# A change to a kernel

A Trainium2 kernel in Tile. Each change is traced through the code before it is run; then its result is given, and at the end why.

## The inputs

From the reference program:

~~~python
D_MODEL = 1024
BATCH = 1
SEQ = 512
DEPTH = 2
N_MEM = 256
NORM_EPS = 1e-6
NEG_INF = -1e30
ATTN_BLOCK = 128
LRU_WIDTH = 1024
LRU_BLOCKS = 16
LRU_BLOCK_DIM = LRU_WIDTH // LRU_BLOCKS
CONV_WIDTH = 4
LRU_C = 8.0
LRU_A_MIN = 0.9
LRU_A_MAX = 0.999
DIL_GROUPS = ((128, 1), (512, 4), (2048, 16))
DIL_HEADS = 4
DIL_HEAD_DIM = 128
DIL_WIDTH = DIL_HEADS * DIL_HEAD_DIM
DIL_QKV = len(DIL_GROUPS) * DIL_WIDTH
MEM_HEADS = 4
MEM_HEAD_DIM = 64
MEM_WIDTH = MEM_HEADS * MEM_HEAD_DIM
NSA_HEADS = 16
NSA_KV_GROUPS = 2
NSA_HEADS_PER_GROUP = NSA_HEADS // NSA_KV_GROUPS
NSA_HEAD_DIM = 64
NSA_WIDTH = NSA_HEADS * NSA_HEAD_DIM
NSA_KV = NSA_KV_GROUPS * NSA_HEAD_DIM
CMP_BLOCK = 32
CMP_STRIDE = 16
SLC_BLOCK = 64
SLC_TOP_N = 8
WIN_SIZE = 512
PHI_HIDDEN = 256
SEL_FORCE = 1e6
N_EVEN = (DEPTH + 1) // 2
N_ODD = DEPTH // 2
HAWK_IN_SPLITS = (LRU_WIDTH, LRU_WIDTH, DIL_QKV, DIL_QKV, DIL_QKV, DIL_WIDTH, MEM_WIDTH, MEM_WIDTH)
HAWK_IN = sum(HAWK_IN_SPLITS)
MEM_LEN = 256
def setup_inputs(seed=0):
    out = dict(first_inputs(seed))
    for name, value in second_inputs(seed + 1).items():
        if name != "x":
            out[name + "_2"] = value
    return out
def setup_inputs(seed=0):
    import zlib
    import numpy as np
    out = dict(_drawn_inputs(seed))
    spreads = {}
    factors = {'hawk_norm': 5.693,
     'hawk_gate_a_b': 8.0,
     'hawk_gate_x_b': 8.0,
     'hawk_mem_norm': 8.0,
     'nsa_norm': 7.273,
     'nsa_pe_k': 8.0,
     'nsa_pe_v': 2.949,
     'nsa_mem_norm': 8.0,
     'mem_2': 3.609,
     'lambda_q1_2': 4.649,
     'lambda_k1_2': 4.924,
     'lambda_q2_2': 8.0,
     'lambda_k2_2': 6.804,
     'diff_subln_g_2': 38.924,
     'w_mem_kv_2': 3.529,
     'w_br_mem_2': 3.528,
     'router_bias_2': 6.895}
    for name, (base, spread) in spreads.items():
        noise = np.random.default_rng([zlib.crc32(name.encode()), seed]).standard_normal(out[name].shape)
        drawn = base * np.exp(spread * noise) if base else spread * noise
        out[name] = __import__('jax').numpy.asarray(drawn.astype(out[name].dtype))
    for name, factor in factors.items():
        out[name] = (out[name] * factor).astype(out[name].dtype)
    return out
~~~

## The kernel

This version passes the check below. Parts that the changes do not touch are left out, as marked.

~~~python
import math
from contextlib import ExitStack, contextmanager
import concourse.bass as bass
import concourse.tile as tile
from concourse import mybir
from concourse.masks import make_identity
F32 = mybir.dt.float32
F32R = mybir.dt.float32r
BF16 = mybir.dt.bfloat16
I32 = mybir.dt.int32
AF = mybir.ActivationFunctionType
OP = mybir.AluOpType
AX = mybir.AxisListType
PSUM = bass.MemoryType.PSUM
DRAM = bass.MemoryType.DRAM
P = 128
T = 512
D = 1024
# ... lines 19 to 26 left out
    0.0007498941849917173, 0.000562341301701963, 0.0004216965171508491, 0.0003162277571391314,
    0.00023713737027719617, 0.00017782794020604342, 0.0001333521504420787]
ALPHA = 4.0 ** 0.25
N_OV = 7
RAW = 6, 2
ORDER = (0, 2, 1, 2, 0, 2, 2, 1, 2, 0, 2, 1)
SLOTS = (16 + N_OV) * P
T2 = (29, 27, 45, 22)
def slopes(n):
    return [float(2.0 ** (-8.0 * (i + 1) / n)) for i in range(n)]
class K:
    def __init__(self, tc, I, es):
        self.tc, self.nc, self.I = tc, tc.nc, I
        pool = lambda name, bufs=1, **kw: es.enter_context(tc.tile_pool(name=name, bufs=bufs, **kw))
        self.cp = pool("const")
        self.wp = pool("work")
# ... lines 43 to 46 left out
    def phase(self, name, t2, e=0, r=0, pj=3, ps=2, pt=2, po=1):
        old = getattr(self, "ph", None), getattr(self, "pp", None), getattr(self, "bufs", None)
        self.bufs = {"t2": t2, "e": e, "r": r, "pj": pj, "ps": ps, "pt": pt, "po": po}
        with self.tc.tile_pool(name=name, bufs=1) as self.ph:
            with self.tc.tile_pool(name=name + "p", bufs=1, space=PSUM) as self.pp:
                yield
        self.ph, self.pp, self.bufs = old
    def t2(self, dt=F32, name="t"):
        return self.ph.tile([P, 512], dt, name=name, tag="t2", bufs=self.bufs["t2"])
    def rt(self, name="r", dt=F32):
        return self.ph.tile([P, 512], dt, name=name, tag="r", bufs=self.bufs["r"])
    def et(self, name="e"):
        return self.ph.tile([P, 1280], F32, name=name, tag="e", bufs=self.bufs["e"])
    def xt(self):
        t = self.wp.tile([P, 2, 512], F32R, name="x", tag="xt", bufs=8)
        return t[:, 0], t[:, 1]
    def x2(self):
        return [self.t2(F32, "x") for _ in range(2)]
    def small(self, shape, dt=F32, name="s", bufs=3):
        return self.ph.tile([P] + list(shape), dt, name=name, tag=name, bufs=bufs)
    def pj(self, name="pj"):
        return self.pp.tile([P, 512], F32, name=name, tag="pj", bufs=self.bufs["pj"])
    def ps(self, name="ps"):
        return self.pp.tile([P, 512], F32, name=name, tag="ps", bufs=self.bufs["ps"])
    def pt(self, name="pt"):
        return self.pp.tile([P, 512], F32, name=name, tag="pt", bufs=self.bufs["pt"])
    def po(self, name="po"):
        return self.pp.tile([P, 512], F32, name=name, tag="po", bufs=self.bufs["po"])
    def hi(self, out, src, scale=1.0, bias=None):
        if bias is not None or not isinstance(scale, float):
            self.nc.scalar.activation(out, src, AF.Identity, bias=0.0 if bias is None else bias, scale=scale)
        elif scale == 1.0:
            self.nc.scalar.copy(out, src)
        else:
            self.nc.scalar.activation(out, src, AF.Copy, scale=scale)
    def lo(self, out, src, h, scale=1.0):
        if isinstance(scale, float) and scale == 1.0:
            self.nc.vector.tensor_tensor(out, src, h.bitcast(F32), op=OP.subtract)
        else:
            self.nc.vector.scalar_tensor_tensor(out, src, scale, h.bitcast(F32), op0=OP.mult, op1=OP.subtract)
    def split(self, src, scale=1.0, name="y"):
        h, l = self.t2(F32R, name + "h"), self.t2(F32R, name + "l")
        n = src.shape[-1]
        self.hi(h[:, :n], src, scale)
        self.lo(l[:, :n], src, h[:, :n], scale)
        return h, l
    def chunk(self, pieces, kt=4):
        raw = self.wp.tile([P, 4, 256], F32, name="wr", tag="wr", bufs=4)
        wh = self.wp.tile([P, 4, 256], F32R, name="wh", tag="wh", bufs=3)
        wl = self.wp.tile([P, 4, 256], F32R, name="wl", tag="wl", bufs=3)
        c = 0
        for ap in pieces:
            n = ap.shape[1]
# ... lines 100 to 102 left out
        ins = self.nc.vector.tensor_tensor(wl[:, :kt, :c], raw[:, :kt, :c], wh[:, :kt, :c].bitcast(F32), op=OP.subtract)
        if self.later:
            with self.tc.issue_after(ins.ins):
# ... lines 106 to 118 left out
        mm(ps, a[0], b[0], start=first, stop=False)
        mm(ps, a[0], b[1], start=False, stop=False)
        mm(ps, a[1], b[0], start=False, stop=last)
    def fm(self, w, x, n=512, cols=2):
        for j in range(cols):
# ... lines 124 to 127 left out
            yield ps
    def tm(self, w, x, tok, ps):
        n = ps.shape[-1]
        for k in range(len(w)):
            self.mm3(ps, [tok(v) for v in x[k]], [v[:, :n] for v in w[k]], k == 0, k == len(w) - 1)
    def rsqrt(self, y, v, n):
        nc = self.nc
        t = self.small([16], name="rs")[:, :n]
        nc.vector.tensor_scalar(t.bitcast(I32), v.bitcast(I32), 1, None, op0=OP.logical_shift_right)
        nc.vector.tensor_scalar(y.bitcast(I32), t.bitcast(I32), -1.0, float(0x5F3759DF), op0=OP.mult, op1=OP.add)
        for _ in range(3):
# ... lines 139 to 145 left out
    def rms(self, x, eps=1e-6):
        nc = self.nc
        s = self.small([5], name="rms")
# ... lines 149 to 151 left out
        nc.vector.tensor_scalar(s[:, 2:3], s[:, 2:3], 1.0 / D, eps, op0=OP.mult, op1=OP.add)
# ... lines 153 to 155 left out
    def transpose_split(self, xs, g=None, pair=None, b=None):
        nc = self.nc
        pair = pair or self.xt
        out = []
        n = P * len(xs)
        for k in range(8):
            ps = self.pt()
            for i, x in enumerate(xs):
                nc.tensor.transpose(ps[:, i * P:(i + 1) * P], x[k // 4][:, k % 4 * P:(k % 4 + 1) * P], self.ident)
            h, l = pair()
            self.hi(h[:, :n], ps[:, :n], 1.0 if g is None else g[:, k:k + 1], None if b is None else b[:, k:k + 1])
            if b is None:
                self.lo(l[:, :n], ps[:, :n], h[:, :n], 1.0 if g is None else g[:, k:k + 1])
            else:
                t = self.t2(F32, "xb")
                nc.vector.tensor_scalar(t, ps, g[:, k:k + 1], b[:, k:k + 1], op0=OP.mult, op1=OP.add)
                self.lo(l[:, :n], t, h[:, :n])
            out.append((h[:, :n], l[:, :n]))
        return out
    def load_x(self, src, i):
        x = self.x2()
        for h in range(2):
            self.nc.sync.dma_start(x[h], src[i * P:(i + 1) * P, h * 512:(h + 1) * 512])
        return x
    def constants(self):
        nc, I, cp = self.nc, self.I, self.cp
        self.ident = cp.tile([P, P], F32, name="ident")
# ... lines 183 to 189 left out
        self.vec = {}
        for r in rows:
            src = self.ph.tile([P, P], F32, name=f"vrow{len(self.vec)}")
# ... lines 193 to 206 left out
    def distances(self, causal):
# ... lines 208 to 213 left out
        nc.gpsimd.affine_select(t, t, pattern=[[-1, 896]], compare_op=OP.is_ge, fill=BIG if causal else 1e3 * BIG,
                                base=384, channel_multiplier=1)
        return t
    def mk(self, name="mk", dt=F32):
        return self.wp.tile([P, 512], dt, name=name, tag="mk", bufs=6)
    def mem_kv(self, name, W, hd, gain):
        nc = self.nc
        xs = []
        for i in range(2):
            m = self.load_x(self.I[name][0], i)
            if gain is not None:
                self.rms(m)
            xs.append(m)
        def pair():
            t = self.t2(F32R, "mx")
            return t[:, :256], t[:, 256:]
        x = self.transpose_split(xs, gain, pair)
        kw = 4 * hd
        khs, kls = [], []
        for c in range(0, kw, 256):
            w = self.wcols(W, c)
            h, l = self.mk("mkh", F32R), self.mk("mkl", F32R)
            h, l = [h[:, :256], h[:, 256:]], [l[:, :256], l[:, 256:]]
            for j, ps in enumerate(self.fm(w, x, n=256)):
                if hd == 128:
                    self.hi(h[j], ps[:, :256])
                    self.lo(l[j], ps[:, :256], h[j])
                else:
                    if j:
                        h, l = self.mk("mkh", F32R), self.mk("mkl", F32R)
                        h, l = [h[:, :256], h[:, 256:]], [l[:, :256], l[:, 256:]]
                    self.dup(ps[:, :256], h, l)
                    khs += h
                    kls += l
            if hd == 128:
                khs += h
                kls += l
        vs = [self.mk("mv") for _ in range(2)]
        for c in range(0, kw, 256):
            w = self.wcols(W, kw + c)
            ps = self.pj()
            for i in range(2):
                self.tm(w, x, lambda v: v[:, i * P:(i + 1) * P], ps[:, i * 256:(i + 1) * 256])
            for i in range(2):
                nc.scalar.copy(vs[i][:, c:c + 256], ps[:, i * 256:(i + 1) * 256])
        return khs, kls, vs
    def dup(self, ps, hs, ls):
        for a in range(2):
            src = ps[a * 64:(a + 1) * 64]
# ... lines 263 to 266 left out
    def qstack(self, ps, scale, n=512):
        out = []
        for a in range(2):
            q = self.t2(F32R, "q2")
            src = ps[a * 64:(a + 1) * 64, :n]
# ... lines 272 to 290 left out
        nc.scalar.activation(e, e, AF.Exp, scale=-1.0, bias=m, accum_out=l)
    def mem_attn(self, q, kv, hd, h, po, half):
# ... lines 293 to 296 left out
        for i in range(0, 4, 2):
# ... lines 298 to 302 left out
            for a in range(2):
                nc.scalar.activation(e[:, (i + a) * 256:(i + a + 1) * 256], ps[:, a * 256:(a + 1) * 256], AF.Exp,
                                     bias=s[:, i + a:i + a + 1], accum_out=s[:, 4 + i + a:5 + i + a])
# ... lines 306 to 319 left out
    def silu2(self, ps, n=512):
        nc = self.nc
        t = self.t2(F32, "sz")[:, :n]
        nc.scalar.activation(t, ps, AF.Tanh, scale=0.5)
        nc.vector.scalar_tensor_tensor(t, t, 1.0, ps, op0=OP.add, op1=OP.mult)
# ... lines 325 to 336 left out
    def hawk(self, x):
        nc, I = self.nc, self.I
        W = I["hawk_w_in"][0]
        cp = self.ph
        dx = cp.tile([P, 384], F32, name="dx")
        nc.gpsimd.iota(dx, pattern=[[-1, 384]], base=128, channel_multiplier=1, allow_small_or_imprecise_dtypes=True)
        for base, cm, pat in ((128, 1, -1), (0, -1, 1)):
            nc.gpsimd.affine_select(dx, dx, pattern=[[pat, 384]], compare_op=OP.is_ge, fill=1e3 * BIG, base=base,
                                    channel_multiplier=cm)
        d1 = cp.tile([P, P], F32, name="d1")
        nc.gpsimd.iota(d1, pattern=[[-4, P]], base=0, channel_multiplier=4, allow_small_or_imprecise_dtypes=True)
        nc.gpsimd.affine_select(d1, d1, pattern=[[-1, P]], compare_op=OP.is_ge, fill=1e3 * BIG, base=0,
                                channel_multiplier=1)
        dm = cp.tile([P, P], I32, name="dm")
        nc.gpsimd.iota(dm, pattern=[[1, P]], base=128, channel_multiplier=-1)
# ... lines 352 to 362 left out
        kv = self.mem_kv("mem", I["hawk_w_mem_kv"][0], 64, self.vec["hawk_mem_norm", 0])
        yb += self.mem_branch(x, W, 7168, kv, 64, 0.125)
        xs = [self.load_x(I["x"][0], i) for i in range(4)]
# ... lines 366 to 368 left out
        for name in ("hawk_gate_a_w", "hawk_gate_x_w"):
            t = self.et("gw")[:, :D].rearrange("p (c j) -> p c j", c=8)
            nc.gpsimd.memset(t, 0.0)
            src = I[name][0].rearrange("(c b) i j -> b i c j", b=2)
# ... lines 373 to 379 left out
        for c4 in range(0, 8, 2):
            at, xi = [], []
            v4 = [self.rt("v") for _ in range(2)]
# ... lines 383 to 427 left out
    def dilated(self, W, x, sp, sl, nscale, dx, d1, d2):
        nc = self.nc
        st = [self.small([4, 2, 2], name=f"st{g}") for g in range(3)]
# ... lines 431 to 485 left out
        for order in range(2):
            a = self.small([4, 3, 2, 2], name="wa")
            src = sd.rearrange("(i p) g c -> p i (g c)", p=P) if order == 0 else sd.rearrange("(p f) g c -> p f (g c)", f=4)
# ... lines 489 to 518 left out
        for a in range(2):
# ... lines 520 to 533 left out
            po = self.po()
# ... lines 535 to 547 left out
    def mem_branch(self, x, W, c0, kv, hd, scale):
        nc = self.nc
        qs = []
        for ps in self.fm(self.wcols(W, c0), x):
# ... lines 552 to 554 left out
        for a in range(2):
            po = self.po()
# ... lines 557 to 562 left out
    def compress(self, psk, psv, cd):
        nc, I = self.nc, self.I
        X = []
        for name, ps in (("nsa_pe_k", psk), ("nsa_pe_v", psv)):
            xt = self.et("cx")[:, :D].rearrange("p (m g n) -> p m g n", m=16, g=2)
            nc.vector.memset(xt[:, :, :, 31:32], 0.0)
            pe = self.vec[name, 0]
            for g in range(2):
                for l in range(2):
                    src = bass.AP(tensor=ps.tensor, offset=ps[g * 64:(g + 1) * 64, l:l + 1].offset,
# ... lines 573 to 576 left out
        ph = self.pj()
# ... lines 578 to 589 left out
        pt = self.pt()
# ... lines 591 to 613 left out
    def nsa(self, x, src, kv):
        nc, I, cp = self.nc, self.I, self.ph
        W = I["nsa_w_in"][0]
        pd = self.distances(False)
        cd = cp.tile([P, 4, 32], F32, name="cd")
        nc.gpsimd.iota(cd, pattern=[[P, 4], [-16, 32]], base=-31, channel_multiplier=1, allow_small_or_imprecise_dtypes=True)
        nc.gpsimd.affine_select(cd, cd, pattern=[[P, 4], [-16, 32]], compare_op=OP.is_ge, fill=1e3 * BIG, base=-31,
                                channel_multiplier=1)
# ... lines 622 to 631 left out
        for b, ps in enumerate(self.fm(w, x)):
# ... lines 633 to 645 left out
        ps = next(self.fm(self.wcols(W, 1792, 128), x, cols=1))
        gl = self.t2(F32, "gl")
        nc.vector.tensor_copy(gl[:48], ps[:48])
        pt = self.pt()
# ... lines 650 to 660 left out
        for c in range(4):
# ... lines 662 to 666 left out
            for a in range(4):
                if a % 2 == 0:
                    sc = self.t2(F32, "sc")
# ... lines 670 to 675 left out
                st = self.small([2, 2, 4], name="nst")
                es = [self.et("ne") for _ in range(2)]
                for i in range(4):
# ... lines 679 to 681 left out
                    lo = 32 if i == 3 else 0
# ... lines 683 to 704 left out
                if a % 2 == 0:
                    po = self.po()
# ... lines 707 to 747 left out
        xs = [self.load_x(src, i) for i in range(4)]
        self.out_proj(y, I["nsa_w_out"][0], 0, xs)
        return xs
    def rope_tables(self):
        nc, cp = self.nc, self.cp
        p = self.ph
        pos = p.tile([P, 4], I32, name="pos")
# ... lines 755 to 790 left out
        nc.vector.tensor_reduce(ls, lp, axis=AX.X, op=OP.add)
# ... lines 792 to 797 left out
    def rope(self, ps, ip, outs):
        nc = self.nc
        i0 = 2 * ip
# ... lines 801 to 815 left out
    def diff_proj(self, x, W, c, out):
# ... lines 817 to 845 left out
        for ip in range(2):
# ... lines 847 to 859 left out
            yield
    def diff_head(self, l, b, qkv, gs, ya):
# ... lines 862 to 864 left out
        st = self.small([2, 2, 4], name="dst")
        es = [self.et("be") for _ in range(2)]
        for i in range(4):
            n = (i + 1) * P
            m = max(256, n)
            for u in range(2):
# ... lines 871 to 873 left out
                self.softmax_neg(es[u][:, off[i]:off[i] + n], ps[:, :n], self.cm[:, 384 - i * P:384 - i * P + n],
                                 st[:, 0, u, i:i + 1], st[:, 1, u, i:i + 1])
        nc.vector.reciprocal(st[:, 1], st[:, 1])
        nc.vector.tensor_scalar(st[:, 1, 1], st[:, 1, 1], self.nlam[:, l:l + 1], None, op0=OP.mult)
        for i in range(4):
            o = slice(off[i], off[i] + (i + 1) * P)
            nc.vector.tensor_scalar(es[1][:, o], es[1][:, o], st[:, 1, 1, i:i + 1], None, op0=OP.mult)
            nc.vector.scalar_tensor_tensor(es[0][:, o], es[0][:, o], st[:, 1, 0, i:i + 1], es[1][:, o],
                                           op0=OP.mult, op1=OP.add)
        yield
        pts = {}
        for grp in ((0,), (1, 3), (2,)):
# ... lines 886 to 888 left out
            for j in grp:
                for i in range(j, 4):
                    nc.tensor.transpose(pt[:, o:o + P], es[0][:, off[i] + j * P:off[i] + (j + 1) * P], self.ident)
# ... lines 892 to 894 left out
        po = self.po()
        for i in range(4):
            for j in range(i + 1):
                nc.tensor.matmul(po[:, i * P:(i + 1) * P], pts[j, i], vt[j // 2][:, j % 2, b * P:(b + 1) * P],
                                 start=j == 0, stop=j == i)
        ss = self.small([2, 4], name="ss")
        on = self.t2(F32, "on")
        for i in range(4):
            nc.scalar.activation(on[:, i * P:(i + 1) * P], po[:, i * P:(i + 1) * P], AF.Square,
# ... lines 904 to 906 left out
        for i in range(4):
            nc.vector.tensor_scalar(on[:, i * P:(i + 1) * P], po[:, i * P:(i + 1) * P], ss[:, 1, i:i + 1], None,
                                    op0=OP.mult)
        yield
        pt = self.pt()
        for i in range(4):
            nc.tensor.transpose(pt[:, i * P:(i + 1) * P], on[:, i * P:(i + 1) * P], self.ident)
        t = self.t2(F32, "yt")
        self.hi(t, pt, gs)
        ya.append(t)
    def diff_attn(self, l, x, W, fill):
        gs = self.small([1], name="gs", bufs=1)
        self.nc.vector.tensor_scalar(gs, self.vec["diff_subln_g_2", 0][:, l:l + 1], 1.0 - self.lam_init[l], None, op0=OP.mult)
        ya, qkv = [], []
        for _ in self.diff_proj(x, W, 0, qkv):
            pass
        for c in range(4):
            side = self.diff_proj(x, W, c + 1, qkv) if c < 3 else fill
            heads = [self.diff_head(l, b, qkv[c], gs, ya) for b in range(2)]
            for step in ORDER:
                if step < 2:
                    next(heads[step], None)
                else:
                    next(side, None)
        return ya
    def conv_branch(self, l, x, W):
        nc = self.nc
        cw = self.vec["conv_w_2", 0][:, l * 12:(l + 1) * 12]
        y = []
        for c in range(2):
            us = []
            for ps in self.fm(self.wcols(W, 4096 + c * 256), x):
                u = self.t2(F32, "cu")
                nc.scalar.copy(u, ps)
                us.append(u)
            vs = []
            for j, ps in enumerate(self.fm(self.wcols(W, 3584 + c * 256), x)):
# ... lines 944 to 952 left out
                vs.append(v)
            for j, ps in enumerate(self.fm(self.wcols(W, 3072 + c * 256), x)):
                nc.vector.tensor_tensor(vs[j], vs[j], ps, op=OP.mult)
                y.append(self.split(vs[j]))
        return y
    def mem_branch2(self, kv, x, W):
        y = []
        for c in range(2):
            qs = [self.split(ps, float(128 ** -0.5), "q") for ps in self.fm(self.wcols(W, 4608 + c * 256), x)]
            for a in range(2):
                po = self.po()
                self.mem_attn(qs[a], kv, 128, 2 * c + a, po, 0)
                y.append(self.split(po))
        return y
    def gated(self, y, wb, gates, m):
        nc = self.nc
        for c in range(4):
            ts = gates(c)
            for j, ps in enumerate(self.fm(self.wcols(wb, c * 256, kt=len(y)), y)):
                t = ts[j]
                nc.vector.scalar_tensor_tensor(t, t, 1.0, ps, op0=OP.add, op1=OP.mult)
                if len(m) <= 2 * c + j:
                    m.append(t)
                else:
                    nc.vector.tensor_tensor(m[2 * c + j], m[2 * c + j], t, op=OP.add)
    def gates(self, b, c, x, W, ts):
        for ps in self.fm(self.wcols(W, 5120 + b * D + c * 256), x):
            t = self.t2(F32, "gt")
            self.nc.scalar.activation(t, ps, AF.Tanh, scale=0.5)
            ts.append(t)
            yield ts
    def gate_fill(self, x, W, ts):
        for c in range(4):
            yield from self.gates(0, c, x, W, ts)
    def ln_stats(self, r):
        nc = self.nc
        s = self.small([20], name="ln")
        for h in range(2):
            nc.vector.bn_stats(s[:, h * 6:(h + 1) * 6], r[h])
        nc.vector.bn_aggr(s[:, 12:14], s[:, 0:12].rearrange("p (h c) -> p h c", h=2))
        nc.vector.tensor_scalar(s[:, 14:15], s[:, 13:14], 1e-5, None, op0=OP.add)
# ... lines 994 to 1002 stand in the diff
            add.tensor_tensor(out[h], out[h], gb[1][h], op=OP.add)
    def bcast(self, ap, l=0):
        ts = []
        for h in range(2):
            t = self.t2(F32, "bc")
            self.nc.sync.dma_start(t, bass.AP(tensor=ap.tensor, offset=ap.offset + l * D + h * 512, ap=[[0, P], [1, 512]]))
            ts.append(t)
        return ts
    def block(self, l, x, src, kv, finish):
        nc, I = self.nc, self.I
        W = I["w_in_2"][l]
        halves = lambda t: [t[:, :512], t[:, 512:]]
        vec = lambda name: self.vec[name, 0][:, l * 8:(l + 1) * 8]
        with self.phase(f"mix{l}", t2=T2[2], e=4):
# ... lines 1017 to 1020 left out
            for _ in fill:
                pass
# ... lines 1023 to 1025 left out
            self.gated(ya, I["w_br_attn_2"][l], lambda c: ts[2 * c:2 * c + 2], m)
            self.gated(yc, I["w_br_conv_2"][l], lambda c: list(self.gates(1, c, x, W, []))[-1], m)
            ym = self.mem_branch2(kv, x, W)
            self.gated(ym, I["w_br_mem_2"][l], lambda c: list(self.gates(2, c, x, W, []))[-1], m)
# ... lines 1030 to 1066 stand in the diff
        nc.gpsimd.iota(self.rev, pattern=[[-1, 16]], base=16, channel_multiplier=0, allow_small_or_imprecise_dtypes=True)
# ... lines 1068 to 1074 stand in the diff
        nc.gpsimd.memset(self.ones, 1.0)
        self.tri = cp.tile([P, P], BF16, name="tri")
        nc.gpsimd.affine_select(self.tri, self.ones, pattern=[[1, P]], compare_op=OP.is_gt, fill=0.0, base=0,
                                channel_multiplier=-1)
# ... lines 1079 to 1086 left out
        self.yd = self.dp.tile([SLOTS, D], F32, name="yd")
    def clear_slots(self):
        nc = self.nc
        z = self.rt("zero")
        nc.gpsimd.memset(z, 0.0)
# ... lines 1092 to 1105 stand in the diff
        for k in range(0, 8, 2):
            pt = self.pt()
            for u in range(2):
                for a in range(2):
                    f = (k + u) % 4 * P
                    nc.tensor.transpose(pt[:, (2 * u + a) * P:(2 * u + a + 1) * P], n[a][(k + u) // 4][:, f:f + P], self.ident)
            t = self.t2(F32, "xr")
            for u in range(2):
                if u:
                    nc.scalar.activation(t[:, 256:], pt[:, 256:], AF.Identity, scale=g[:, k + 1:k + 2], bias=b[:, k + 1:k + 2])
                else:
                    nc.vector.tensor_scalar(t[:, :256], pt[:, :256], g[:, k:k + 1], b[:, k:k + 1], op0=OP.mult, op1=OP.add)
            xr.append(t)
        for a in range(2):
            for k in range(8):
                o = k % 2 * 256 + a * P
                nc.tensor.matmul(pl[:, (i0 + a) * 16:(i0 + a + 1) * 16], xr[k // 2][:, o:o + P], self.wrt[:, k],
# ... lines 1123 to 1159 stand in the diff
        nc.tensor.matmul(pp[:, :64], self.tri, sel.rearrange("p i e -> p (i e)"), start=True, stop=False)
# ... lines 1161 to 1171 stand in the diff
            nc.vector.tensor_scalar(inc, cnt[:, 0], lim, None, op0=OP.is_gt)
            tt(nov, nov, inc, op=OP.add)
        nc.vector.tensor_tensor_scan(out=inc, data0=self.one16, data1=nov, initial=0.0, op0=OP.mult, op1=OP.add)
# ... lines 1175 to 1191 stand in the diff
            nc.vector.tensor_copy(slot[:, :, j], slotf[:, j])
        eb = self.small([N_OV, 16], name="reb", bufs=1)
        tt(eb, inc[:, None, :].to_broadcast([P, N_OV, 16]), self.ov[:, :, None].to_broadcast([P, N_OV, 16]), op=OP.is_le)
        ebf = self.small([8], name="rebf", bufs=1)
# ... lines 1196 to 1202 stand in the diff
        out = []
        for k in range(0, kt, 2):
            self.n += 1
            if self.n % 5 in (0, 2):
                raw = self.wp.tile([P, 2, 512], F32, name="wr", tag="wr", bufs=4)
            else:
                raw = self.ph.tile([P, 2, 512], F32, name="mr", tag="mr", bufs=RAW[0])
            if self.n % 2:
                wh = self.wp.tile([P, 2, 512], F32R, name="wh", tag="wh", bufs=3)
                wl = self.wp.tile([P, 2, 512], F32R, name="wl", tag="wl", bufs=3)
            else:
                wh = self.ph.tile([P, 2, 512], F32R, name="mh", tag="mh", bufs=RAW[1])
                wl = self.ph.tile([P, 2, 512], F32R, name="ml", tag="ml", bufs=RAW[1])
            self.nc.sync.dma_start(raw, ap[k * P:(k + 2) * P].rearrange("(k p) c -> p k c", p=P))
            self.nc.scalar.copy(wh, raw)
            self.nc.vector.tensor_tensor(wl, raw, wh.bitcast(F32), op=OP.subtract)
            out += [(wh[:, i], wl[:, i]) for i in range(2)]
        return out
    def f4(self, dt=F32R, name="f4"):
        return self.ph.tile([P, D], dt, name=name, tag="f4", bufs=8)
    def expert_in(self, xs, oh, n):
        nc = self.nc
        xT = []
        for k in range(0, 8, 2):
            pt = self.pt()
            for u in range(2):
                f = slice((k + u) * P, (k + u + 1) * P)
                for i in range(4):
                    for part in range(2):
                        nc.tensor.matmul(pt[:, u * n:(u + 1) * n], xs[i][part][:, f], oh[:, i], start=i == 0 and part == 0,
                                         stop=i == 3 and part == 1)
# ... lines 1234 to 1244 stand in the diff
        pg, pu = self.pj(), self.pj()
        whole = lambda v: v
        self.tm(self.wrows(wg, 8), xT, whole, pg)
        hs = self.t2(F32, "hs")
        nc.scalar.activation(hs, pg, AF.Silu)
        self.tm(self.wrows(wu, 8), xT, whole, pu)
# ... lines 1251 to 1257 stand in the diff
        nc = self.nc
        for c in range(2):
            py = self.pj()
            self.tm(self.wrows(wd[:, c * 512:(c + 1) * 512], 4), hT, lambda v: v, py)
# ... lines 1262 to 1277 stand in the diff
                self.expert_down(hT, W[2][e - 1], self.yd[(e - 1) * P:e * P])
            hT = h2
            if e % 2:
                xT = nx
# ... lines 1282 to 1292 stand in the diff
                ev = nc.values_load(ovi[0:1, bass.ds(b, 1)], engines=[mybir.EngineType.SP], min_val=0, max_val=15)
                row = b * P + 16 * P
                we = [w[bass.ds(ev, 1)].rearrange("o k c -> (o k) c") for w in W]
                oh = self.f4(F32R, "oh").rearrange("p (i a s) -> p i a s", i=4, a=2)
                for i in range(4):
                    nc.vector.tensor_scalar(oh[:, i, 1], cur, slotf[:, 0, i:i + 1], None, op0=OP.is_equal)
                    nc.vector.scalar_tensor_tensor(oh[:, i, 0], cur, slotf[:, 1, i:i + 1], oh[:, i, 1].bitcast(F32),
                                                   op0=OP.is_equal, op1=OP.add)
                nc.vector.tensor_scalar(cur, cur, float(P), None, op0=OP.add)
# ... lines 1302 to 1319 stand in the diff
        lam = self.vec["hawk_lambda", 0]
        s = self.ph.tile([P, 5, 8], F32, name="sp")
        a, z, z2, acc, out = [s[:, i] for i in range(5)]
        nc.scalar.activation(a, lam, AF.Abs)
        nc.scalar.activation(a, a, AF.Exp, scale=-1.0)
        nc.vector.tensor_scalar(z, a, 2.0, None, op0=OP.add)
        nc.vector.reciprocal(z, z)
# ... lines 1327 to 1337 left out
def body(tc, I, out, stop=None):
    with ExitStack() as es:
# ... lines 1340 to 1345 left out
        mid = [k.dp.tile([T, D], F32, name=f"mid{i}") for i in range(3)]
# ... lines 1347 to 1350 left out
        kv1 = lambda: k.mem_kv("mem", I["nsa_w_mem_kv"][0], 64, k.vec["nsa_mem_norm", 0])
        kv2 = lambda: k.mem_kv("mem_2", I["w_mem_kv_2"][0], 128, None)
        src = mid[0]
        if stop and stop.endswith("1"):
            src = I["hawk_out"][0]
            with k.phase("pre", t2=40, e=2, r=2):
                if stop == "first1":
                    k.clear_slots()
                xs = [k.load_x(src, i) for i in range(4)]
# ... lines 1360 to 1362 left out
                x = k.transpose_split(xs, k.vec["nsa_norm", 0] if stop == "nsa1" else None)
                kv = kv1() if stop == "nsa1" else kv2()
        else:
            with k.phase("hawk", t2=T2[0], e=4, r=11):
                xs = [k.load_x(I["x"][0], i) for i in range(4)]
                for t in xs:
                    k.rms(t)
                x = k.transpose_split(xs, k.vec["hawk_norm", 0])
# ... lines 1371 to 1377 left out
                x = k.transpose_split(xs, k.vec["nsa_norm", 0])
                kv = kv1()
        if stop == "first1":
            src1 = src
        else:
            with k.phase("nsa", t2=T2[1], e=5, r=6):
                xs = k.nsa(x, src, kv)
# ... lines 1385 to 1389 left out
                x = k.transpose_split(xs, k.vec["final_norm", 0])
                kv = kv2()
                g = k.bcast(I["final_norm"])
                for t in xs:
                    for h in range(2):
                        nc.vector.tensor_tensor(t[h], t[h], g[h], op=OP.mult)
# ... lines 1396 to 1401 stand in the diff
            store(mid[2], n)
# ... lines 1403 to 1409 stand in the diff
            if stop == "ln1":
                return
            src1 = mid[2]
def kernel(**inputs):
# ... lines 1414 to 1417 left out
    arrays, I = {}, {}
    for name, v in inputs.items():
        a = np.ascontiguousarray(v)
        arrays["in_" + name] = a
        I[name] = nc.dram_tensor("in_" + name, a.shape, mybir.dt.from_np(a.dtype), kind="ExternalInput").ap()
    out = nc.dram_tensor("out_0", (1, T, D), F32, kind="ExternalOutput").ap()
# ... lines 1424 to 1427 left out
~~~

## The check

Each version is built for the chip and then run in the instruction-level simulator with its race detector on. The run must end, and the outputs must be finite and agree with the reference within bounds. A version can fail by a data race, a semaphore race, a deadlock, NaN or inf, wrong values, a read of memory that it has not written, or a refusal by the build. The simulator fills memory that was never written with NaN and refuses most reads of bytes that still belong to an earlier tile. Tile gives a tile its slot at its first write; tiles of one tag take their slots in the order in which the code first writes them, while other ready work may be reordered; a deadlock over slots is found when the kernel is built.

## Change 1, to the kernel above

~~~diff
--- before.py
+++ after.py
@@ -994,9 +994,12 @@
         self.rsqrt(s[:, 15:16], s[:, 14:15], 1)
         nc.vector.scalar_tensor_tensor(s[:, 16:17], s[:, 12:13], -1.0, s[:, 15:16], op0=OP.mult, op1=OP.mult)
         return s[:, 12:13], s[:, 15:16], s[:, 16:17]
-    def normal(self, r, st):
+    def normal(self, r, st, vector=0):
         for h in range(2):
-            self.nc.scalar.activation(r[h], r[h], AF.Identity, scale=st[1], bias=st[2])
+            if vector:
+                self.nc.vector.tensor_scalar(r[h], r[h], st[0], st[1], op0=OP.subtract, op1=OP.mult)
+            else:
+                self.nc.scalar.activation(r[h], r[h], AF.Identity, scale=st[1], bias=st[2])
     def affine(self, out, n, gb, mul, add):
         for h in range(2):
             mul.tensor_tensor(out[h], n[h], gb[0][h], op=OP.mult)
@@ -1030,37 +1033,47 @@
             mg = [self.split(t, 0.5) for t in m]
             gb = [self.bcast(I["ln1_g_2"], l), self.bcast(I["ln1_b_2"], l)]
             wo = I["w_out_2"][l]
-            x1 = []
+            xs = [self.load_x(src, i) for i in range(4)]
+            x1 = [None] * 4
             pl = self.ps()
+            side = iter(())
             for i in range(0, 4, 2):
-                xs = [self.load_x(src, i + a) for a in range(2)]
                 for c in range(0, D, 256):
                     w = self.wcols(wo, c)
                     ps = self.pj()
                     for a in range(2):
                         self.tm(w, mg, lambda v: v[:, (i + a) * P:(i + a + 1) * P], ps[:, a * 256:(a + 1) * 256])
                     for a in range(2):
-                        t = xs[a][c // 512][:, c % 512:c % 512 + 256]
+                        t = xs[i + a][c // 512][:, c % 512:c % 512 + 256]
                         nc.vector.scalar_tensor_tensor(t, t, ALPHA, ps[:, a * 256:(a + 1) * 256], op0=OP.mult, op1=OP.add)
-                for a in range(2):
-                    self.normal(xs[a], self.ln_stats(xs[a]))
-                self.logits(xs, vec("ln1_g_2"), vec("ln1_b_2"), pl, i)
-                for a in range(2):
-                    x1.append(self.wp.tile([P, D], F32, name="x1", tag="xt", bufs=8))
-                    self.affine(halves(x1[-1]), xs[a], gb, nc.gpsimd, nc.gpsimd if i else nc.vector)
+                    next(side, None)
+                side = self.after_mix(l, xs, i, gb, pl, x1)
+            for _ in side:
+                pass
             rt = self.route(pl)
         with self.phase(f"moe{l}", t2=T2[3], pj=5, ps=0, pt=3, po=0):
-            xs = []
-            for i in range(4):
-                h, lo = self.wp.tile([P, D], F32R, name="x1h", tag="xt", bufs=8), self.f4(F32R, "x1l")
-                self.hi(h, x1[i])
-                self.lo(lo, x1[i], h)
-                xs.append((h, lo))
-            f, kv = self.moe(l, x1, xs, rt)
             gb = [self.bcast(I["ln2_g_2"], l), self.bcast(I["ln2_b_2"], l)]
-            for i in range(4):
-                self.normal(f[i], self.ln_stats(f[i]))
+            f, kv = self.moe(l, x1, rt)
             return finish(f, gb, vec("ln2_g_2"), vec("ln2_b_2")), kv
+    def after_mix(self, l, xs, i0, gb, pl, x1):
+        nc = self.nc
+        vec = lambda name: self.vec[name, 0][:, l * 8:(l + 1) * 8]
+        st = [self.ln_stats(xs[i0 + a]) for a in range(2)]
+        yield
+        for a in range(2):
+            self.normal(xs[i0 + a], st[a], a)
+        yield
+        self.logits(xs[i0:i0 + 2], vec("ln1_g_2"), vec("ln1_b_2"), pl, i0)
+        yield
+        for a in range(2):
+            t = self.x2()
+            self.affine(t, xs[i0 + a], gb, nc.gpsimd, nc.gpsimd)
+            h, lo = [self.wp.tile([P, D], F32R, name="x1", tag="xt", bufs=8) for _ in range(2)]
+            for u in range(2):
+                o = slice(u * 512, (u + 1) * 512)
+                self.hi(h[:, o], t[u])
+                self.lo(lo[:, o], t[u], h[:, o])
+            x1[i0 + a] = h, lo
     def moe_constants(self):
         nc, cp = self.nc, self.cp
         self.rev = cp.tile([P, 16], F32, name="rev")
@@ -1068,7 +1081,7 @@
         self.e128 = cp.tile([P, 16], F32, name="e128")
         nc.gpsimd.iota(self.e128, pattern=[[P, 16]], base=0, channel_multiplier=0, allow_small_or_imprecise_dtypes=True)
         self.iota = cp.tile([P, P], F32, name="iota")
-        nc.gpsimd.iota(self.iota, pattern=[[1, P]], base=0, channel_multiplier=0, allow_small_or_imprecise_dtypes=True)
+        nc.gpsimd.iota(self.iota, pattern=[[1, P]], base=1, channel_multiplier=0, allow_small_or_imprecise_dtypes=True)
         self.ov = cp.tile([P, N_OV], F32, name="ov")
         nc.gpsimd.iota(self.ov, pattern=[[1, N_OV]], base=0, channel_multiplier=0, allow_small_or_imprecise_dtypes=True)
         self.ones = cp.tile([P, P], BF16, name="ones")
@@ -1092,14 +1105,15 @@
         blocks = [self.yd[i * P:(i + 1) * P] for i in range(16, 16 + N_OV)]
         self.later = [lambda d=d: nc.gpsimd.dma_start(d.rearrange("p (h c) -> p h c", h=2),
                                                       z[:, None, :].to_broadcast([P, 2, 512])) for d in blocks]
-    def first_max(self, v, oh, t, mx, n, k):
-        nc = self.nc
+    def first_max(self, v, oh, t, mx):
+        nc = self.nc
+        bc = lambda u: u[:, :, None].to_broadcast([P, 4, 16])
         nc.vector.tensor_reduce(mx, v, axis=AX.X, op=OP.max)
-        nc.vector.tensor_tensor(t, v, mx[:, :, None].to_broadcast([P, n, k]), op=OP.is_equal)
-        nc.vector.tensor_tensor(t, t, self.rev[:, None, :k].to_broadcast([P, n, k]), op=OP.mult)
-        m2 = self.small([4], name="fm2")[:, :n]
+        nc.vector.tensor_tensor(t, v, bc(mx), op=OP.is_equal)
+        nc.vector.tensor_tensor(t, t, self.rev[:, None, :].to_broadcast([P, 4, 16]), op=OP.mult)
+        m2 = self.small([4], name="fm2")
         nc.vector.tensor_reduce(m2, t, axis=AX.X, op=OP.max)
-        nc.vector.tensor_tensor(oh, t, m2[:, :, None].to_broadcast([P, n, k]), op=OP.is_equal)
+        nc.vector.tensor_tensor(oh, t, bc(m2), op=OP.is_equal)
     def logits(self, n, g, b, pl, i0):
         nc = self.nc
         xr = []
@@ -1123,37 +1137,22 @@
                                  start=k == 0, stop=k == 7)
     def route(self, pl):
         nc = self.nc
-        S = [self.small([4, 16], name=f"rt{j}", bufs=1) for j in range(7)]
-        sc, a, b, oh1, oh2, sm, pos = S
-        q = self.small([10, 4], name="rq", bufs=1)
+        tt = nc.vector.tensor_tensor
+        keep = lambda shape, dt, name: self.wp.tile([P] + shape, dt, name=name, tag=name, bufs=1)
+        sc, a, oh1, oh2, sm = [self.small([4, 16], name=f"rt{j}", bufs=1) for j in range(5)]
+        q = self.small([4, 4], name="rq", bufs=1)
         bc = lambda v: v[:, :, None].to_broadcast([P, 4, 16])
-        tt = nc.vector.tensor_tensor
+        v4 = lambda t: t.rearrange("p i (g e) -> p i g e", g=4)
         tt(sc, pl[:, :64].rearrange("p (i e) -> p i e", i=4), self.rb[:, None, :].to_broadcast([P, 4, 16]), op=OP.add)
-        nc.vector.tensor_reduce(q[:, 0], sc, axis=AX.X, op=OP.max)
+        self.first_max(sc, oh1, a, q[:, 0])
         tt(sc, sc, bc(q[:, 0]), op=OP.subtract)
         nc.scalar.activation(sc, sc, AF.Exp)
-        nc.vector.tensor_reduce(q[:, 1], sc, axis=AX.X, op=OP.add)
-        nc.vector.reciprocal(q[:, 1], q[:, 1])
-        tt(sc, sc, bc(q[:, 1]), op=OP.mult)
-        gm = self.small([3, 4, 4], name="rg", bufs=1)
-        nc.vector.tensor_reduce(gm[:, 0], sc.rearrange("p i (g e) -> p i g e", g=4), axis=AX.X, op=OP.max)
-        self.first_max(gm[:, 0], gm[:, 1], gm[:, 2], q[:, 2], 4, 4)
-        ge = gm[:, 1, :, :, None].to_broadcast([P, 4, 4, 4])
-        v4 = lambda t: t.rearrange("p i (g e) -> p i g e", g=4)
-        nc.vector.tensor_scalar(sm, sc, 1.0, None, op0=OP.add)
-        tt(v4(sm), v4(sm), ge, op=OP.mult)
-        nc.vector.tensor_scalar(sm, sm, -1.0, None, op0=OP.add)
-        self.first_max(sm, oh1, a, q[:, 3], 4, 16)
+        gm = self.small([4, 4], name="rg", bufs=1)
+        nc.vector.tensor_reduce(gm, v4(oh1), axis=AX.X, op=OP.max)
+        nc.vector.scalar_tensor_tensor(v4(sm), v4(sc), 1.0, gm[:, :, :, None].to_broadcast([P, 4, 4, 4]), op0=OP.add,
+                                       op1=OP.mult)
         nc.vector.scalar_tensor_tensor(sm, oh1, -4.0, sm, op0=OP.mult, op1=OP.add)
-        self.first_max(sm, oh2, a, q[:, 4], 4, 16)
-        wv = self.wp.tile([P, 2, 4], F32, name="rw", tag="rw", bufs=1)
-        for j, oh in enumerate((oh1, oh2)):
-            tt(a, oh, sc, op=OP.mult)
-            nc.vector.tensor_reduce(wv[:, j], a, axis=AX.X, op=OP.add)
-        tt(q[:, 5], wv[:, 0], wv[:, 1], op=OP.add)
-        nc.vector.reciprocal(q[:, 5], q[:, 5])
-        for j in range(2):
-            tt(wv[:, j], wv[:, j], q[:, 5], op=OP.mult)
+        self.first_max(sm, oh2, a, q[:, 1])
         sel = self.small([4, 16], BF16, name="rsel", bufs=1)
         tt(sel, oh1, oh2, op=OP.add)
         pp = self.ps()
@@ -1161,11 +1160,22 @@
         for i in range(3):
             for j in range(i + 1, 4):
                 nc.tensor.matmul(pp[:, j * 16:(j + 1) * 16], self.ones, sel[:, i], start=False, stop=i == 2)
-        pc = self.ps()
+        rank = keep([4, 16], F32, "rank")
+        p4 = pp[:, :64].rearrange("p (i e) -> p i e", i=4)
+        nc.vector.scalar_tensor_tensor(rank, p4, 1.0, sel, op0=OP.add, op1=OP.mult)
+        pos = self.small([4, 16], name="rpos", bufs=1)
+        nc.vector.tensor_copy(pos, p4)
+        pc = self.po()
         for i in range(4):
             nc.tensor.matmul(pc[:, :16], self.ones, sel[:, i], start=i == 0, stop=i == 3)
-        cnt = self.small([6, 16], name="rc", bufs=1)
+        cnt = self.small([4, 16], name="rc", bufs=1)
         nc.vector.tensor_copy(cnt[:, 0], pc[:, :16])
+        wv = keep([2, 4], F32, "rw")
+        tt(a, oh2, sc, op=OP.mult)
+        nc.vector.tensor_reduce(wv[:, 1], a, axis=AX.X, op=OP.add)
+        nc.vector.tensor_scalar(wv[:, 0], wv[:, 1], 1.0, None, op0=OP.add)
+        nc.vector.reciprocal(wv[:, 0], wv[:, 0])
+        tt(wv[:, 1], wv[:, 1], wv[:, 0], op=OP.mult)
         nov, inc, bse = cnt[:, 1], cnt[:, 2], cnt[:, 3]
         nc.vector.tensor_scalar(nov, cnt[:, 0], 128.5, None, op0=OP.is_gt)
         for lim in (256.5, 384.5):
@@ -1175,17 +1185,11 @@
         tt(bse, inc, nov, op=OP.subtract)
         nc.vector.tensor_scalar(bse, bse, 128.0, 15.0 * 128.0, op0=OP.mult, op1=OP.add)
         tt(bse, bse, self.e128, op=OP.subtract)
-        nc.vector.tensor_copy(pos, pp[:, :64].rearrange("p (i e) -> p i e", i=4))
-        rank = self.wp.tile([P, 4, 16], F32, name="rank", tag="rank", bufs=1)
-        tt(sm, oh1, oh2, op=OP.add)
-        nc.vector.scalar_tensor_tensor(rank, pos, 1.0, sm, op0=OP.add, op1=OP.mult)
-        nc.vector.tensor_scalar(rank, rank, -1.0, None, op0=OP.add)
         nc.vector.tensor_scalar(a, pos, 127.5, None, op0=OP.is_gt)
         tt(a, a, bse[:, None, :].to_broadcast([P, 4, 16]), op=OP.mult)
         tt(pos, pos, a, op=OP.add)
         tt(pos, pos, self.e128[:, None, :].to_broadcast([P, 4, 16]), op=OP.add)
-        slot = self.wp.tile([P, 4, 2], I32, name="rslot", tag="rslot", bufs=1)
-        slotf = self.wp.tile([P, 2, 4], F32, name="rslotf", tag="rslotf", bufs=1)
+        slot, slotf = keep([4, 2], I32, "rslot"), keep([2, 4], F32, "rslotf")
         for j, oh in enumerate((oh1, oh2)):
             tt(a, oh, pos, op=OP.mult)
             nc.vector.tensor_reduce(slotf[:, j], a, axis=AX.X, op=OP.add)
@@ -1196,7 +1200,7 @@
         nc.vector.tensor_reduce(ebf[:, :N_OV], eb, axis=AX.X, op=OP.add)
         nc.vector.tensor_scalar(ebf[:, :N_OV], ebf[:, :N_OV], 15.0, None, op0=OP.min)
         nc.vector.tensor_copy(ebf[:, 7:8], inc[:, 15:16])
-        ovi = self.wp.tile([P, 8], I32, name="rovi", tag="rovi", bufs=1)
+        ovi = keep([8], I32, "rovi")
         nc.vector.tensor_copy(ovi, ebf)
         return slot, slotf, rank, wv, ovi
     def wrows(self, ap, kt):
@@ -1234,11 +1238,11 @@
             h, lo = self.split(pt[:, :2 * n], 1.0, "xg")
             xT += [(h[:, u * n:(u + 1) * n], lo[:, u * n:(u + 1) * n]) for u in range(2)]
         return xT
-    def expert_slots(self, rank, e):
+    def expert_slots(self, rank, e, eng):
         oh = self.f4(F32R, "oh").rearrange("p (i a s) -> p i a s", i=4, a=2)
         for a in range(2):
             for i in range(4):
-                self.nc.gpsimd.tensor_scalar(oh[:, i, a], self.iota, rank[:, i, e + a:e + a + 1], None, op0=OP.is_equal)
+                eng.tensor_scalar(oh[:, i, a], self.iota, rank[:, i, e + a:e + a + 1], None, op0=OP.is_equal)
         return oh.rearrange("p i a s -> p i (a s)")
     def expert_up(self, xT, wg, wu):
         nc = self.nc
@@ -1251,7 +1255,7 @@
         nc.vector.tensor_tensor(hs, hs, pu, op=OP.mult)
         pt = self.pt()
         for k in range(4):
-            nc.tensor.transpose(pt[:, k * P:(k + 1) * P], hs[:, k * P:(k + 1) * P], self.ident)
+            self.last_pe = nc.tensor.transpose(pt[:, k * P:(k + 1) * P], hs[:, k * P:(k + 1) * P], self.ident)
         h, lo = self.split(pt, 1.0, "h")
         return [(h[:, k * P:(k + 1) * P], lo[:, k * P:(k + 1) * P]) for k in range(4)]
     def expert_down(self, hT, wd, yrow):
@@ -1262,16 +1266,16 @@
             yo = self.t2(F32, "yo")
             nc.scalar.copy(yo, py)
             nc.scalar.dma_start(yrow[:, c * 512:(c + 1) * 512], yo)
-    def moe(self, l, x1, xs, rt):
+    def moe(self, l, xs, rt):
         nc, I, tc = self.nc, self.I, self.tc
         slot, slotf, rank, wv, ovi = rt
         kv = self.mem_kv("mem_2", I["w_mem_kv_2"][l + 1], 128, None) if l == 0 else None
         W = [I[n][l] for n in ("w_exp_gate_2", "w_exp_up_2", "w_exp_down_2")]
-        xT = self.expert_in(xs, self.expert_slots(rank, 0), 256)
+        xT = self.expert_in(xs, self.expert_slots(rank, 0, nc.vector), 256)
         hT = None
         for e in range(16):
             if e % 2 == 0:
-                nx = self.expert_in(xs, self.expert_slots(rank, e + 2), 256) if e < 14 else None
+                nx = self.expert_in(xs, self.expert_slots(rank, e + 2, nc.gpsimd), 256) if e < 14 else None
             o = e % 2 * P
             h2 = self.expert_up([[v[:, o:o + P] for v in t] for t in xT], W[0][e], W[1][e])
             if e:
@@ -1282,11 +1286,14 @@
         self.expert_down(hT, W[2][15], self.yd[15 * P:16 * P])
         f = []
         for i in range(4):
-            f.append(self.x2())
-            for h in range(2):
-                nc.scalar.activation(f[i][h], x1[i][:, h * 512:(h + 1) * 512], AF.Copy, scale=ALPHA)
+            with tc.issue_after(self.last_pe.ins):
+                f.append(self.x2())
+                for h in range(2):
+                    o = slice(h * 512, (h + 1) * 512)
+                    nc.gpsimd.tensor_tensor(f[i][h], xs[i][0][:, o].bitcast(F32), xs[i][1][:, o].bitcast(F32), op=OP.add)
+                    nc.scalar.activation(f[i][h], f[i][h], AF.Copy, scale=ALPHA)
         cur = self.small([P], name="cur", bufs=1)
-        nc.vector.tensor_scalar(cur, self.iota, 16.0 * P, None, op0=OP.add)
+        nc.vector.tensor_scalar(cur, self.iota, 16.0 * P - 1.0, None, op0=OP.add)
         nov = nc.values_load(ovi[0:1, 7:8], min_val=0, max_val=N_OV)
         with tc.If(nov > 0):
             with tc.For_i(0, nov, 1) as b:
@@ -1302,18 +1309,18 @@
                 xT = self.expert_in(xs, oh.rearrange("p i a s -> p i (a s)"), 256)
                 xT = [[v[:, :P] for v in t] for t in xT]
                 self.expert_down(self.expert_up(xT, we[0], we[1]), we[2], self.yd[bass.ds(row, P)])
+        gs = []
         for i in range(4):
-            gs = []
             for j in range(2):
                 g = self.f4(F32, "yg")
                 nc.gpsimd.indirect_dma_start(out=g, out_offset=None, in_=self.yd,
                                              in_offset=bass.IndirectOffsetOnAxis(ap=slot[:, i, j:j + 1], axis=0))
                 gs.append(g)
-            for h in range(2):
-                o = slice(h * 512, (h + 1) * 512)
-                nc.scalar.activation(gs[0][:, o], gs[0][:, o], AF.Copy, scale=wv[:, 0, i:i + 1])
-                nc.gpsimd.tensor_tensor(f[i][h], f[i][h], gs[0][:, o], op=OP.add)
-                nc.vector.scalar_tensor_tensor(f[i][h], gs[1][:, o], wv[:, 1, i:i + 1], f[i][h], op0=OP.mult, op1=OP.add)
+        for i in range(4):
+            for j in range(2):
+                for h in range(2):
+                    nc.vector.scalar_tensor_tensor(f[i][h], gs[2 * i + j][:, h * 512:(h + 1) * 512], wv[:, j, i:i + 1],
+                                                   f[i][h], op0=OP.mult, op1=OP.add)
         return f, kv
     def softplus_neg(self):
         nc = self.nc
@@ -1396,6 +1403,8 @@
                 store(mid[1], xs)
                 src1 = mid[1]
         def between(n, gb, g, b):
+            for t in n:
+                k.normal(t, k.ln_stats(t))
             x = k.transpose_split(n, g, None, b)
             for t in n:
                 k.affine(t, t, gb, nc.gpsimd, nc.gpsimd)
@@ -1403,7 +1412,14 @@
             return x
         def final(n, gb, g, b):
             for i, t in enumerate(n):
-                k.affine(t, t, gb, nc.vector, nc.gpsimd)
+                st = k.ln_stats(t)
+                if i < 3:
+                    k.normal(t, st)
+                    k.affine(t, t, gb, nc.vector, nc.gpsimd)
+                else:
+                    for h in range(2):
+                        nc.vector.scalar_tensor_tensor(t[h], t[h], st[0], gb[0][h], op0=OP.subtract, op1=OP.mult)
+                        nc.vector.scalar_tensor_tensor(t[h], t[h], st[1], gb[1][h], op0=OP.mult, op1=OP.add)
             store(out[0], n)
         for l in range(2):
             x, kv = k.block(l, x, src1, kv, final if l or stop == "ln1" else between)
~~~

### Trace

1. Hunks in order.
   - `normal` gains a Vector path.
   - `block` loads all four `xs` pairs (tag t2) up front, runs `after_mix` as a generator between column chunks, stores `x1` as (h, lo) in tag xt, and moves ln2's `gb` ahead of `moe`.
   - `self.iota` base goes 0→1.
   - `first_max` loses its shape arguments.
   - `route` is rewritten: smaller `q` and `cnt`, `pc` on the po tag, and `rank` stored one higher.
   - `expert_slots` takes an engine, and `last_pe` is kept.
   - `moe` rebuilds `f` from h+lo, shifts `cur`, and holds eight `yg` tiles.
   - `between` and `final` do the normalising.

2. `normal`, vector path: `(r - st[0]) * st[1]`. `ln_stats` returns (s[12], s[15], s[16]), that is mean, rstd, -mean·rstd. Both paths compute (r-mean)·rstd. Both scalars are [P,1] fp32, and the update is in place at the same address, so reads and writes coincide. The formula agrees.

3. Does the generator run fully and in order? At i=0, `side = iter(())`, so four `next` calls return None. Then `side = after_mix(..., 0, ...)`. At i=2: c=0 runs the ln stats, c=256 normalises, c=512 does logits, c=768 does affine and split and ends. The default `None` absorbs the end. The next `side` is for rows 2 and 3 and is drained by `for _ in side`. That body starts after all four chunks of i=2 updated `xs[2]` and `xs[3]`. `x1` gets all four entries before `moe`. `i0` and `xs` are passed as arguments, so late binding does no harm.

4. "ln" has three slots: two statistics tiles live across the first yields, and nothing else in the output loop asks for that tag. `pl` takes one ps slot of 2. The logits groups (a, k=0..7) finish one by one in one bank, as eight consecutive matmuls each. The matmuls between go to pj banks. A later `start` clears the written bits of `pl` only after earlier groups are complete; the PSUM page of the Trainium skill says bits, not data, are cleared. Earlier columns survive.

5. t2 in the mix phase has 45 slots. At the output stage: mg 16, gb 4, xs 8 = 28, plus at most 8 dying `m` = 36; then logits' four `xr` and up to four affine temporaries. This fits.

6. Tag xt has 8 slots, 4 KiB each. The block input `x` holds 8; its last readers are the `gates(2, ...)` matmuls, before the output loop. New: four h and four lo = 8. The old set was four x1 and four x1h, also 8. Their last readers are `expert_in` inside the dynamic loop and the `f` adds; `between` writes new xt tiles after that. No circular wait appears here.

7. `hi(h[:, o], t[u])` then `lo(lo[:, o], t[u], h[:, o])` fill both halves, o = 0:512 and 512:1024. `expert_in` reads `xs[i][part][:, f]`, with f up to 1024. Every byte is written first.

8. `first_max`: t = equality·rev, with rev = 16..1, so the maximum is positive and `oh` marks the first maximum only. Old routing chose the group holding the largest probability, then the largest in it: the global top. New `oh1` is that, and `gm` is the maximum of `oh1` per group. `sm` = (exp+1)·gm lies in [1,2] in the group and is 0 outside; subtracting 4·oh1 leaves the top at -2. The second maximum lies in the group. The weights: the top has exp(0)=1, so w0 = 1/(1+e2) and w1 = e2·w0, equal to the old normalised ratio. The 4-D operands match in shape, and gm's broadcast pattern is what `tensor_tensor` took before.

9. Ranks: `(p4 + 1) * sel` gives 1-based ranks for chosen pairs and 0 otherwise. Iota is 1..128, so 0 never matches and rank 129 and above falls out. `cur = iota + 2047` starts at 2048 = 16·128, matching unshifted `slotf`. `pos` is copied from `p4` itself, without the +1. The left-out constants could use `self.iota`; no other printed line does.

10. `cnt` has rows 0..3, and `nov, inc, bse` use 1..3. `pc` on po takes the single po bank after attention finished with it. `pp` is the second ps slot. `rank` has one PSUM input (`p4`) and an SBUF bf16 `sel`, legal on Vector. `a` is scratch, used in sequence on Vector.

11. Does the early `gb` exhaust t2 in the moe phase (22 slots)? Held throughout: 4. `mem_kv`: 4 + 4 + 8 = 16. For the experts: xT 8, nx 8, so 20. At e=0: `hs` is the 21st, h the 22nd, and l takes hs's slot after the transposes. At e=1 all 22 are taken: gb 4, xT 8, nx 8, hT 2. `hs` waits. The pu matmuls do not read `hs`, and their pj slot is free, so they may go ahead; they are xT's last readers, and 8 slots return. Then hs, h, l and the two `yo` of expert 0 fit.

12. Middle trip, e=2: gb 4, xT 8, hT(1) 2, new nx 8 = 22. `hs` waits again, and xT is needed until e=3. Does anything free without `hs`? `expert_down` for expert 1 does `self.tm(..., hT, ..., py)`; those matmuls need pj only. pg2, pu2, py, py are four of 5 banks. After both, hT(1)'s two slots return: `hs` takes one, h the other, l the slot of `hs` after the transposes. Now `yo` waits: gb 4, xT 8, nx 8, h2 2. pg2 and pu2 are free by then, so pg3 and pu3 join the two waiting py: four banks. Those matmuls finish xT, freeing 8, and `yo` proceeds. Weight tiles (wr, mr, wh, mh) depend only on PE progress. Each wait has a releaser that is ready work, so no cycle; it costs overlap. e=4..13 repeat this; e=14 has no nx.

13. After expert 15: gb 4 + f 8 = 12. The dynamic loop adds xT 8 = 20, hs 21, h 22, and l takes hs's slot; `yo` follows xT's release. This closes inside the loop body alone, as it must.

14. f4 has 8 slots: the `oh` tiles die before the gathers, and eight `yg` fill the tag exactly, with no ninth. `gs[2*i+j]` matches the append order, and `wv[:, j, i]` the slot's j.

15. `issue_after(self.last_pe.ins)` wraps GpSimd and Scalar work; an edge is only for the instruction's own engine, so no circular order. `f` = ALPHA·(h+lo), from SBUF operands, legal on GpSimd.

16. `between` normalises, then transposes; `final` for i=3 computes (t-mean)·g, then ·rstd + b, the same function. `gb` lives in the open phase, since `finish` is called inside it.

17. Weighing: values agree hunk by hunk, and no unwritten byte was found. The riskiest new access is the early `gb` in the 22-slot t2 tag; it is closed by `self.tm(self.wrows(wd[...], 4), hT, lambda v: v, py)`, which frees hT without needing a t2 slot. A deadlock over slots remains the chief doubt, since it rests on later ready matmuls going first. The forecast is a pass.

Verdict before the run: it passes the check (chance of passing: 73 in 100).

### Result

The version deadlocked.

~~~text
DeadlockException: Deadlock detected!
Tile xgh_18903 (needed by I-18853, BassTileConditionalBlock from kernel.py::1298) is waiting for a slot of tag 't2' of pool 'moe0' (bufs=22); only 12 of that tag's slots are held (by bc_15085, bc_15087, bc_15089, bc_15091, x_18813, x_18814, x_18819, x_18820, x_18825, x_18826, x_18831, x_18832), but this control-flow block can't start until as many are free as its body uses.
If the tiles on a line above must be live at the same time, raise bufs= for their tag or give some of them another tag.
  line 1440, in kernel: with tile.TileContext(nc) as tc:
~~~

## Trying a fix

The conditional block in `moe` starts only when as many t2 slots are free as its body uses. The message lists 12 held: four `bc` tiles, ln2's `gb`, and eight `x` tiles, `f`. That leaves 10 of 22. The body writes eight split tiles for `xT`, one `hs`, an `h`/`l` pair and two `yo`, 13 in all. Step 13 instead counted on reuse, and on `yo` following a release, after the block had begun. Neither can help before it starts, and `f` and `gb` are read only after it. The change set this off by moving `gb` ahead of `moe`; with `f` alone, 14 slots are free. A repair must supply at least three. Moving this one line back supplies four; a larger `T2[3]` would need space that the printed lines do not establish.

~~~diff
--- before.py
+++ after.py
@@ -1053,6 +1053,6 @@
             rt = self.route(pl)
         with self.phase(f"moe{l}", t2=T2[3], pj=5, ps=0, pt=3, po=0):
+            f, kv = self.moe(l, x1, rt)
             gb = [self.bcast(I["ln2_g_2"], l), self.bcast(I["ln2_b_2"], l)]
-            f, kv = self.moe(l, x1, rt)
             return finish(f, gb, vec("ln2_g_2"), vec("ln2_b_2")), kv
     def after_mix(self, l, xs, i0, gb, pl, x1):
~~~

Only the eight `f` tiles hold t2 when the block is due, so 14 slots cover even all 13 body tiles without reuse. The four `gb` tiles come after it and make 12, leaving ten for `finish`. No space is added. The f4 tag is empty of live tiles before the block, which needs one `oh`. What remains is a later fault that the build never reached, in the routing, the eight gathers or the final normalising; a pass is likely. Chance of passing: 86 in 100.

The patched version passed the check.

The run confirms that 14 free slots suffice where 10 did not; it was not run on a chip. It cures the fault, giving up the early load of ln2's `gb`. "must supply at least three" is unproven: the runs put the need between 11 and 14, and 13 counts tiles written. "read only after it" is false for `f`, which the `AF.Copy` scaling reads before the block. Raising `T2[3]` by four would leave the same 14 free, given space.

## Why change 1 failed

What decides is the count at entry: Tile schedules a `tc.If` block as one discrete unit, so slots that only its own body would free cannot help it to start, and tiles still needed after the block stay held. Before the change the order of two lines protected it, since ln2's broadcasts were written after `moe` returned. The refusal and the pass bracket the body's need without printing it.

On a chip. The build stops while the instructions are being ordered, so no program exists and nothing reaches a chip.

The trace in hindsight. Step 13 went wrong. It counted what is held correctly, then let the body run as ordinary code: "The dynamic loop adds xT 8 = 20, hs 21, h 22, and l takes hs's slot". It assumed that recycling inside the block is enough, so that 10 free would just do. Nothing printed supported that for a conditional block, and the refusal at exactly 10 shows otherwise.

A count of the tiles written in `expert_in`, `expert_up` and `expert_down`, set against the free slots before and after the change, would have shown the lost margin at `tc.If`.

Steps 11 and 12 reason about recycling among the unrolled experts. The message reports no fault there, and the patched version passed with that code unchanged, though with `gb` no longer held. Step 17 named the right risk, the early `gb` in t2, but closed it with the `hT` release, which concerns the unrolled experts and not the block.

To carry over. When a change makes tiles live across a `tc.If` block, subtract every tile of the tag held at its entry from `bufs`, and compare the remainder with the slots that the body uses for tiles not already held. The number of tiles of that tag that the body writes is a safe count for it; these runs do not show whether some reuse inside the body lowers the need, only that the reuse which step 13 credited did not bring it down to 10.
